# A change to a kernel

A Trainium2 kernel in Tile for eight cores. Each change is traced through the code before it is run; then its result is given, and at the end why.

## The inputs

From the reference program:

~~~python
D_MODEL = 1024
BATCH = 1
SEQ = 512
DEPTH = 1
MEM_LEN = 256
N_BRANCH = 3
MIX_W = D_MODEL // 2
CONV_K = 3
SB_HEADS = 8
SB_HEAD_DIM = MIX_W // SB_HEADS
SB_BLOCK = 128
RET_HEADS = 4
RET_HEAD_DIM = MIX_W // RET_HEADS
RET_CHUNK = 128
XA_HEADS = 4
XA_HEAD_DIM = D_MODEL // XA_HEADS
D_FF = 4 * D_MODEL
ROPE_BASE = 10000.0
EPS = 1e-6
SPLIT_POINTS = tuple(MIX_W * i for i in range(1, 11))
IN_COLS = 10 * MIX_W + N_BRANCH * D_MODEL
kernel_name = "hybrid_gated_conv_stickbreak_retention_block"
_drawn_inputs = setup_float32
def setup_float32(seed: int = 0) -> dict:
    key = jax.random.key(0)
    ks = jax.random.split(key, 20)
    f32 = jnp.float32
    def nrm(k, shape, scale):
        return jax.random.normal(k, shape, f32) * scale
    return {
        "x": nrm(ks[0], (BATCH, SEQ, D_MODEL), 1.0),
        "mem": nrm(ks[1], (BATCH, MEM_LEN, D_MODEL), 1.0),
        "norm_mix_g": 1.0 + nrm(ks[2], (DEPTH, D_MODEL), 0.02),
        "w_in": nrm(ks[3], (DEPTH, D_MODEL, IN_COLS), D_MODEL ** -0.5),
        "b_gate": nrm(ks[4], (DEPTH, N_BRANCH, D_MODEL), 0.02),
        "conv_w": nrm(ks[5], (DEPTH, CONV_K, MIX_W), CONV_K ** -0.5),
        "conv_b": nrm(ks[6], (DEPTH, MIX_W), 0.02),
        "ret_norm_g": 1.0 + nrm(ks[7], (DEPTH, MIX_W), 0.02),
        "w_branch": nrm(ks[8], (DEPTH, N_BRANCH, MIX_W, D_MODEL), MIX_W ** -0.5),
        "w_o": nrm(ks[9], (DEPTH, D_MODEL, D_MODEL), D_MODEL ** -0.5),
        "norm_xa_g": 1.0 + nrm(ks[10], (DEPTH, D_MODEL), 0.02),
        "norm_mem_g": 1.0 + nrm(ks[11], (DEPTH, D_MODEL), 0.02),
        "w_xq": nrm(ks[12], (DEPTH, D_MODEL, D_MODEL), D_MODEL ** -0.5),
        "w_xkv": nrm(ks[13], (DEPTH, D_MODEL, 2 * D_MODEL), D_MODEL ** -0.5),
        "w_xo": nrm(ks[14], (DEPTH, D_MODEL, D_MODEL), D_MODEL ** -0.5),
        "norm_mlp_g": 1.0 + nrm(ks[15], (DEPTH, D_MODEL), 0.02),
        "w_up": nrm(ks[16], (DEPTH, D_MODEL, D_FF), D_MODEL ** -0.5),
        "w_down": nrm(ks[17], (DEPTH, D_FF, D_MODEL), D_FF ** -0.5),
        "final_g": 1.0 + nrm(ks[18], (D_MODEL,), 0.02),
    }
def setup_float32(seed=0):
    import zlib
    import numpy as np
    out = dict(_drawn_inputs(seed))
    spreads = {}
    factors = {'b_gate': 8.0,
     'conv_b': 5.815,
     'ret_norm_g': 8.0,
     'norm_xa_g': 8.0,
     'norm_mem_g': 8.0,
     'norm_mlp_g': 9.959,
     'final_g': 8.51}
    for name, (base, spread) in spreads.items():
        noise = np.random.default_rng([zlib.crc32(name.encode()), seed]).standard_normal(out[name].shape)
        drawn = base * np.exp(spread * noise) if base else spread * noise
        out[name] = __import__('jax').numpy.asarray(drawn.astype(out[name].dtype))
    for name, factor in factors.items():
        out[name] = (out[name] * factor).astype(out[name].dtype)
    return out
def setup_inputs():
    return {k: jnp.asarray(v).astype(jnp.bfloat16) for k, v in setup_float32(0).items()}
~~~

## The kernel

This version passes the check below.

~~~python
import math
import numpy as np
import ml_dtypes
import concourse.bass as bass
from concourse import mybir
BF = mybir.dt.bfloat16
FH = mybir.dt.float16
F32 = mybir.dt.float32
AF = mybir.ActivationFunctionType
ALU = mybir.AluOpType
AX = mybir.AxisListType
G8 = [list(range(8))]
EPS = 1e-6
bf16 = ml_dtypes.bfloat16
def input_shard_spec():
    c = ("core_a", "core_b", "hbm")
    return {"w_up": (None, None, c), "w_down": (None, c, None), "w_xkv": (None, None, c)}
def _consts():
    pos = np.arange(512, dtype=np.float64)
    inv = 10000.0 ** (-np.arange(0, 128, 2, dtype=np.float64) / 128)
    ang = pos[:, None] * inv[None, :]
    cos = np.concatenate([np.cos(ang).T, np.cos(ang).T], 0)
    sin = np.concatenate([np.sin(ang).T, np.sin(ang).T], 0)
    sc = np.zeros((8, 128, 5))
    for c in range(8):
        h, p = c // 2, c % 2
        lg = math.log1p(-(2.0 ** (-5.0 - h)))
        sc[c] = np.array([lg, 128 * p * lg, -128 * p * lg, -128 * p, 128 * p])
    return np.concatenate([cos, sin], 1).astype(np.float16), sc.astype(np.float32)
def kernel(tc, ins, outs):
    nc = tc.nc
    out = outs[0]
    mm = nc.tensor.matmul
    pid = nc.sync.partition_id()
    hd = nc.sync.snap(pid // 2)
    gpid = nc.gpsimd.partition_id()
    ghd = nc.gpsimd.snap(gpid // 2)
    gpar = nc.gpsimd.snap(gpid % 2)
    tpid = nc.tensor.partition_id()
    tpar = nc.tensor.snap(tpid % 2)
    tisv = nc.tensor.snap(tpid // 4)
    vpid = nc.vector.partition_id()
    vpar = nc.vector.snap(vpid % 2)
    def qblk(par, b):
        return bass.ds(par * 128, 128) if b == 0 else bass.ds(par * -128 + 384, 128)
    nc.scalar.preload_act_table_set("natural_log_exp_and_others")
    tabs_np, sc_np = _consts()
    tdram = nc.inline_tensor(tabs_np, name="rtab")
    sdram = nc.inline_tensor(sc_np, name="stab")
    sbuf = tc.sbuf_pool(name="sb", bufs=1)
    psum = tc.psum_pool(name="ps", bufs=7)
    psumj = tc.psum_pool(name="psj", bufs=1)
    wkp = tc.sbuf_pool(name="wk", bufs=2)
    with sbuf as sb, psum as pp, psumj as ppj, wkp as wk:
        def PS(dt=F32, shape=None):
            if dt == F32:
                return pp.tile(shape or [128, 512], F32, tag="ps", name="ps")
            return pp.tile(shape or [128, 1024], dt, tag="ps", name="psb")
        share = dict(wb01="w16a", wxo="w16a", wo="w16b", wmlp="w16b", ya0="wrg", ya1="zz",  mt="mxt", h3a0="xt0", h3a1="xt1", rd0="wg",
                     ball0="wrq", ball1="wrk", tm0="sp0", tm1="a0", tm2="sig")
        share.update(pd0="hT0", pd1="hT1", x2s="cv", x20="og", rd2="wcch", sq30="tab", sq31="dec", sq32="u", t30="vrt", pd2="wsqk", ya2="wsvcb", xg3="wkv", osq="qk", cch="kT", sig="sp0", x21="rsd")
        def T(name, shape, dt=FH):
            return sb.tile(shape, dt, name=name, tag=share.get(name, name))
        dma = nc.sync.dma_start
        E3 = {mybir.EngineType.PE, mybir.EngineType.Activation, mybir.EngineType.DVE, mybir.EngineType.SP}
        def load(tile_, src, n=1):
            k, d = src.shape[1], src.shape[2]
            for c in range(k):
                for e in range(n):
                    w = d // n
                    dma(out=tile_[:, c, e * w:e * w + w], in_=src[:, c, e * w:e * w + w])
        xts = [T(f"xt{q}", [128, 2, 1024], BF) for q in range(2)]
        xr = ins["x"][0].rearrange("(i p) d -> p i d", p=128)
        ct = T("ct", [128, 960], BF)
        vrg = T("vrg", [8, 128], BF)
        for i in range(4):
            dma(out=xts[i // 2][:, i % 2, :], in_=xr[:, i, :])
        nc.scalar.dma_start(out=vrg[:], in_=ins["norm_mix_g"].rearrange("o (k p) -> (o k) p", p=128))
        csc = T("csc", [128, 5], F32)
        nc.scalar.dma_start(out=csc[:], in_=sdram[bass.ds(nc.scalar.partition_id(), 1), :, :].rearrange("o p f -> (o p) f"))
        o = 0
        cdict = {}
        for nme, w in [("ident", 128), ("rot", 128), ("sel", 64), ("negl", 128), ("neg1", 128), ("one", 128), ("strict", 128), ("negbig", 128)]:
            cdict[nme] = ct[:, o:o + w]
            o += w
        ident, rot, sel, negl, neg1, one, strict, negbig = [cdict[k] for k in ("ident", "rot", "sel", "negl", "neg1", "one", "strict", "negbig")]
        nc.vector.memset(ct[:, 0:320], 0.0)
        def sel_(dst, base, cm, step, op, fill):
            nc.gpsimd.affine_select(out=dst, in_=dst, pattern=[[step, dst.shape[1]]], compare_op=op, fill=fill, base=base, channel_multiplier=cm)
        sel_(ident, 0, 1, -1, ALU.not_equal, 1.0)
        vrow = T("vrow", [48, 128], BF)
        nc.gpsimd.memset(vrow[:], 0.0)
        vd = nc.gpsimd.dma_start
        for n, nm in enumerate(["norm_mem_g", "norm_xa_g", "norm_mlp_g"]):
            vd(out=vrow[8 * n + 8:8 * n + 16, :], in_=ins[nm].rearrange("o (k p) -> (o k) p", p=128))
        vd(out=vrow[32:40, :], in_=ins["final_g"].rearrange("(k p) -> k p", p=128))
        vd(out=vrow[40:43, :], in_=ins["b_gate"][0].rearrange("n (t p) -> (n t) p", p=128)[bass.ds(gpid * 3, 3), :])
        vd(out=vrow[43:44, :], in_=ins["ret_norm_g"].rearrange("o (h p) -> (o h) p", p=128)[bass.ds(ghd, 1), :])
        vd(out=vrow[44:47, 64:128], in_=ins["conv_w"][0][:, bass.ds(gpid * 64, 64)])
        vd(out=vrow[47:48, 64:128], in_=ins["conv_b"][:, bass.ds(gpid * 64, 64)])
        wr = ins["w_in"][0].rearrange("(k p) f -> p k f", p=128)
        wg = T("wg", [128, 8, 384], BF)
        wrq = T("wrq", [128, 8, 128], BF)
        wrk = T("wrk", [128, 8, 128], BF)
        wrg = T("wrg", [128, 8, 128], BF)
        wrv = T("wrv", [128, 8, 128], BF)
        wsqk = T("wsqk", [128, 8, 128], BF)
        wcch = T("wcch", [128, 8, 128], BF)
        wsvcb = T("wsvcb", [128, 8, 128], BF)
        tab = T("tab", [128, 2, 512])
        dec = T("dec", [128, 768])
        dma(out=wsqk[:, :, 0:64], in_=wr[:, :, bass.ds(pid * 64 + 512 * 3, 64)])
        dma(out=wsqk[:, :, 64:128], in_=wr[:, :, bass.ds(pid * 64 + 512 * 4, 64)])
        dma(out=wsvcb[:, :, 0:64], in_=wr[:, :, bass.ds(pid * 64 + 512 * 5, 64)])
        dma(out=wsvcb[:, :, 64:128], in_=wr[:, :, bass.ds(pid * 64, 64)])
        dma(out=wrv[:], in_=wr[:, :, bass.ds(hd * 128 + 512 * 8, 128)])
        dma(out=wrq[:], in_=wr[:, :, bass.ds(hd * 128 + 512 * 6, 128)])
        dma(out=wrk[:], in_=wr[:, :, bass.ds(hd * 128 + 512 * 7, 128)])
        dma(out=tab[:].rearrange("p a b -> p (a b)"), in_=tdram[:, :])
        dma(out=wg[:], in_=wr[:, :, bass.ds(pid * 384 + 5120, 384)])
        dma(out=wrg[:], in_=wr[:, :, bass.ds(hd * 128 + 512 * 9, 128)])
        dma(out=wcch[:, :, 0:64], in_=wr[:, :, bass.ds(pid * 64 + 512, 64)])
        dma(out=wcch[:, :, 64:128], in_=wr[:, :, bass.ds(pid * 64 + 1024, 64)])
        mt = T("mt", [128, 2, 1024], BF)
        dma(out=mt[:], in_=ins["mem"][0].rearrange("(i p) d -> p i d", p=128))
        zz = T("zz", [128, 2, 8, 256])
        wkv = T("wkv", [128, 8, 256], BF)
        kvr = ins["w_xkv"][0].rearrange("(k p) f -> p k f", p=128)
        for k in range(4):
            dma(out=wkv[:, 2 * k:2 * k + 2], in_=kvr[:, 2 * k:2 * k + 2])
        mT = zz[:, 1]
        wb01 = T("wb01", [128, 8, 1024], BF)
        wbr = ins["w_branch"][0]
        for q in range(2):
            for c in range(4):
                dma(out=wb01[64 * q:64 * q + 64, 2 * c:2 * c + 2], in_=wbr[1 - q].rearrange("(r p) d -> p r d", p=64)[:, 2 * c:2 * c + 2])
        wb2 = T("wb2", [128, 4, 1024], BF)
        load(wb2[:], wbr[2].rearrange("(r p) d -> p r d", p=128), 2)
        xo = T("xo", [64, 1024], BF)
        dma(out=xo[:], in_=ins["x"][0][bass.ds(pid * 64, 64), :])
        wo = T("wo", [128, 8, 1024], BF)
        wxq = T("wxq", [128, 8, 1024], BF)
        wxr = ins["w_xq"][0].rearrange("(k p) d -> p k d", p=128)
        wor = ins["w_o"][0].rearrange("(k p) d -> p k d", p=128)
        load(wo[:], wor, 2)
        junk = T("junk", [128, 512], BF)
        nc.vector.memset(junk[:], 0.0)
        nc.vector.memset(ct[:, 320:576], -1.0)
        nc.vector.memset(ct[:, 576:832], 1.0)
        nc.vector.memset(ct[:, 832:960], 0.0)
        sel_(sel, -64, 1, -1, ALU.not_equal, 1.0)
        sel_(strict, 0, -1, 1, ALU.is_gt, 0.0)
        sel_(negl, 0, 1, -1, ALU.is_ge, 0.0)
        sel_(rot[:, 0:64], -64, 1, -1, ALU.not_equal, -1.0)
        sel_(rot[:, 64:128], 0, 1, -1, ALU.not_equal, 1.0)
        sel_(negbig, 0, -1, 1, ALU.is_gt, -1e30)
        reld = [wk.tile([128, 128 * nj], FH, name=f"sm{b}", bufs=1) for b, nj in ((0, 2), (1, 4))]
        for b, nj in ((0, 2), (1, 4)):
            nc.gpsimd.iota(reld[b][:], pattern=[[-128, nj], [1, 128]], base=384 * b, channel_multiplier=-1, allow_small_or_imprecise_dtypes=True)
        gfb, gfc = T("gfb", [128, 256], BF), T("gfc", [64, 256], BF)
        for jq in range(4):
            for t_, n in ((gfb, 32), (gfc, 16)):
                vd(out=t_[n * jq:n * jq + n, :], in_=ins["final_g"][256 * jq:256 * jq + 256].unsqueeze(0).to_broadcast([n, 256]))
        jps = ppj.tile([128, 512], F32, name="jps")
        def warm(n):
            for _ in range(n):
                mm(jps[:], lhsT=junk[:, 0:128], rhs=junk[:], start=True, stop=True)
        idh = T("idh", [128, 128])
        nc.vector.tensor_copy(idh[:], ident)
        qsc = T("qsc", [128, 1], F32)
        nc.vector.memset(qsc[0:64, :], 0.125)
        nc.vector.memset(qsc[64:128, :], 1.0)
        epst = T("epst", [128, 1], F32)
        nc.vector.memset(epst[:], EPS)
        def st_sq(src, i, ss, rs):
            jk = wk.tile([128, 512], BF, name="sqj")
            jk2 = wk.tile([128, 512], BF, name="sqj2", bufs=1)
            nc.scalar.activation(jk[:], src[:, 0:512], AF.Square, accum_out=ss[:, i:i + 1])
            nc.vector.scalar_tensor_tensor(jk2[:], src[:, 512:1024], 1.0, src[:, 512:1024], ALU.mult, ALU.mult, accum_out=rs[:, i:i + 1])
        def st_add(i, ss, rs):
            nc.vector.tensor_tensor(rs[:, i:i + 1], rs[:, i:i + 1], ss[:, i:i + 1], ALU.add)
        def st_rs(i, ss, rs):
            nc.scalar.activation(rs[:, i:i + 1], rs[:, i:i + 1], AF.Ln, scale=1.0 / 1024, bias=epst[:])
            nc.scalar.activation(rs[:, i:i + 1], rs[:, i:i + 1], AF.Exp, scale=-0.5)
        def st_dg(i, rs, dg):
            nc.vector.tensor_scalar(dg[:], ident, rs[:, i:i + 1], None, ALU.mult)
        def evac(dst, src, g, k, e=None):
            if (k if e is None else e) % 2 == 0:
                nc.scalar.activation(dst, src, AF.Copy, scale=g[:, k:k + 1])
            else:
                nc.vector.tensor_scalar(dst, src, g[:, k:k + 1], None, ALU.mult)
        hTs = [T(f"hT{q}", [128, 4, 512]) for q in range(2)]
        hT = [hTs[k // 4][:, k % 4, :] for k in range(8)]
        xs = [xts[i // 2][:, i % 2, :] for i in range(4)]
        xss, xrs = T("xss", [128, 4], F32), T("xrs", [128, 4], F32)
        xdg = [T(f"xdg{i}", [128, 128]) for i in range(4)]
        def proj_k(ps, w, k):
            mm(ps, lhsT=w[:, k, :], rhs=hT[k], start=k == 0, stop=k == 7)
        def proj(w, m=128, ps=None):
            ps = PS()[0:m, :] if ps is None else ps
            for k in range(8):
                proj_k(ps, w, k)
            return ps
        def sig1(src, bias, N=512):
            y = wk.tile([128, N], F32, name="ge", bufs=3)
            if bias is None:
                nc.scalar.activation(y[:], src, AF.Exp, scale=-1.0)
            else:
                nc.scalar.activation(y[:], src, AF.Exp, scale=-1.0, bias=bias)
            nc.vector.tensor_scalar(y[:], y[:], 1e13, None, ALU.min)
            return y
        def sig2(dst, y):
            nc.scalar.activation(y[:], y[:], AF.Ln, bias=1.0)
            nc.scalar.activation(dst, y[:], AF.Exp, scale=-1.0)
        s64 = lambda ap: ap.rearrange("p (s r) -> p s r", s=8)
        vsb = T("vsb", [128, 4, 64])
        vrt = T("vrt", [128, 4, 128])
        vmean = T("vmean", [128, 4], F32)
        mss, mrs = T("mss", [128, 2], F32), T("mrs", [128, 2], F32)
        mdg = [T(f"mdg{i}", [128, 128]) for i in range(2)]
        br = T("br0", [128, 8, 64])
        brr = T("br1", [128, 8, 64])
        nc.gpsimd.memset(brr[:], 0.0)
        gs = [T(f"gs{t}", [128, 8, 64]) for t in range(3)]
        u = T("u", [128, 514])
        nc.vector.memset(u[64:128, 0:2], 0.0)
        W = [512 - 128 * i for i in range(4)]
        with tc.manual_schedule(engines=E3):
            warm(9)
            gp_ = PS(BF)
            nc.tensor.transpose(gp_[:, 0:8], vrg[:], ident[0:8, 0:8])
            g_mix = T("gmix", [128, 8], F32)
            tps = [PS() for _ in range(6)]
            def xmm(tp, i, k):
                mm(tp[:, 128 * i:128 * i + 128], lhsT=xs[i][:, 128 * k:128 * k + 128], rhs=xdg[i][:], start=True, stop=True)
            st = (xss, xrs)
            st_sq(xs[0], 0, *st)
            st_add(0, *st)
            st_sq(xs[1], 1, *st)
            st_rs(0, *st)
            st_add(1, *st)
            st_sq(xs[2], 2, *st)
            st_dg(0, xrs, xdg[0])
            st_rs(1, *st)
            st_add(2, *st)
            nc.vector.tensor_copy(g_mix[:], gp_[:, 0:8])
            for k in range(6):
                xmm(tps[k], 0, k)
            st_sq(xs[3], 3, *st)
            st_dg(1, xrs, xdg[1])
            st_rs(2, *st)
            st_add(3, *st)
            for k in range(6):
                xmm(tps[k], 1, k)
            st_dg(2, xrs, xdg[2])
            st_rs(3, *st)
            st_dg(3, xrs, xdg[3])
            for k in range(6):
                xmm(tps[k], 2, k)
            for k in range(6):
                xmm(tps[k], 3, k)
                evac(hT[k], tps[k][:], g_mix, k)
            for k in range(6, 8):
                tp = PS()
                for i in range(4):
                    xmm(tp, i, k)
                evac(hT[k], tp[:], g_mix, k)
            qkp, svp = PS(), PS()
            for k in range(4):
                proj_k(qkp[:], wsqk, k)
            for k in range(4, 8):
                proj_k(svp[:], wsvcb, k - 4)
                proj_k(qkp[:], wsqk, k)
            qk = T("qk", [128, 512])
            nc.scalar.activation(qk[:], qkp[:], AF.Copy, scale=qsc[:])
            dece = []
            for b in range(2):
                e_ = wk.tile([128, 512], F32, name="ge", bufs=3)
                nc.scalar.activation(e_[:, 0:256 + 256 * b], reld[b][:], AF.Exp, scale=csc[:, 0:1], bias=csc[:, 1 + b:2 + b])
                dece.append(e_)
            def decm(b):
                n = 256 + 256 * b
                nc.vector.scalar_tensor_tensor(dec[:, 256 * b:256 * b + n], reld[b][:], csc[:, 3 + b:4 + b], dece[b][:, 0:n], ALU.is_ge, ALU.mult)
            for k in range(4, 8):
                proj_k(svp[:], wsvcb, k)
            kps = PS()
            mm(kps[0:64, :], lhsT=sel, rhs=qk[:], start=True, stop=True)
            kT = T("kT", [64, 512])
            nc.vector.tensor_copy(kT[:], kps[0:64, :])
            decm(0)
            svcb = T("svcb", [128, 512])
            nc.scalar.activation(svcb[:], svp[:], AF.Copy)
            vp = PS().rearrange("p (i e) -> p i e", i=4)
            def vproj(i):
                for k in range(8):
                    mm(vp[:, i, :], lhsT=hT[k][:, 128 * i:128 * i + 128], rhs=wrv[:, k, :], start=k == 0, stop=k == 7)
            vproj(0)
            zt = [PS() for _ in range(3)]
            zps = [zt[0][:, 0:512], zt[1][:, 0:384], zt[2][:, 0:256], zt[1][:, 384:512]]
            sps, spt = [None] * 4, [None] * 4
            for i in reversed(range(4)):
                mm(zps[i], lhsT=kT[:, 128 * i:128 * i + 128], rhs=qk[0:64, 128 * i:512], start=i != 1, stop=False, skip_group_check=True)
            def sp1(i):
                t_ = wk.tile([128, 512], F32, name="sbt")
                nc.vector.tensor_scalar(t_[:, 0:W[i]], zps[i], 30.0, None, ALU.min)
                spt[i] = t_
            def sp2(i):
                t_ = spt[i]
                nc.scalar.activation(t_[:, 0:W[i]], t_[:, 0:W[i]], AF.Exp)
                nc.scalar.activation(t_[:, 0:W[i]], t_[:, 0:W[i]], AF.Ln, bias=1.0)
            def sp3(i):
                s_ = T(f"sp{i}", [128, W[i]])
                nc.vector.tensor_tensor(s_[:], zps[i], spt[i][:, 0:W[i]], ALU.max)
                nc.vector.tensor_tensor(s_[:, 0:128], s_[:, 0:128], strict, ALU.mult)
                sps[i] = s_
            def qproj(w):
                ps = PS()[:, 0:256]
                for k in range(8):
                    for b in range(2):
                        mm(ps[:, 128 * b:128 * b + 128], lhsT=w[:, k, :], rhs=hTs[k // 4][:, k % 4, qblk(tpar, b)], start=k == 0 and b == 0, stop=k == 7, skip_group_check=True)
                return ps
            def ropeA(p_, n, N):
                b_ = wk.tile([128, N], FH, name=f"rb{n}", bufs=1)
                nc.scalar.activation(b_[:], p_, AF.Copy, scale=1.0 if n == 0 else 128 ** -0.5)
                t2 = wk.tile([128, N], FH, name=f"rt2{n}", bufs=1)
                if n == 0:
                    for b in range(2):
                        nc.gpsimd.tensor_tensor(t2[:, 128 * b:128 * b + 128], b_[:, 128 * b:128 * b + 128], tab[:, 0, qblk(gpar, b)], ALU.mult)
                else:
                    nc.gpsimd.tensor_tensor(t2[:], b_[:], tab[:, 0, :], ALU.mult)
                return b_, t2
            def ropeB(b_, N):
                rp = PS()[:, 0:N]
                mm(rp, lhsT=rot, rhs=b_[:], start=True, stop=True)
                return rp
            def ropeC(rp, t2, n, N):
                t1 = wk.tile([128, N], FH, name=f"rt1{n}", bufs=1)
                if n == 0:
                    for b in range(2):
                        nc.vector.tensor_tensor(t1[:, 128 * b:128 * b + 128], rp[:, 128 * b:128 * b + 128], tab[:, 1, qblk(vpar, b)], ALU.mult)
                else:
                    nc.vector.tensor_tensor(t1[:], rp, tab[:, 1, :], ALU.mult)
                q_ = T(f"qr{n}", [128, N])
                nc.vector.tensor_tensor(q_[:], t1[:], t2[:], ALU.add)
                return q_
            def acc(i):
                z = zps[i]
                mm(z[:, 0:128], lhsT=ident, rhs=negbig, start=False, stop=False, skip_group_check=True)
                for j in reversed(range(i + 1, 4)):
                    mm(z[:, 128 * (j - i):W[i]], lhsT=neg1, rhs=sps[j][:], start=False, stop=False, skip_group_check=True)
                mm(z, lhsT=negl, rhs=sps[i][:], start=False, stop=True, skip_group_check=True)
            a_s = [T(f"a{i}", [128, W[i]]) for i in range(4)]
            def aexp(i):
                nc.scalar.activation(a_s[i][:], zps[i], AF.Exp)
            def gate_k(ps, t, k0, k1):
                for k in range(k0, k1):
                    mm(ps[:], lhsT=wg[:, k, 128 * t:128 * t + 128], rhs=hT[k], start=k == 0, stop=k == 7)
            def gate(t):
                ps = PS()
                for k in range(8):
                    mm(ps[:], lhsT=wg[:, k, 128 * t:128 * t + 128], rhs=hT[k], start=k == 0, stop=k == 7)
                return ps
            sp1(3)
            sp1(2)
            sp2(3)
            vproj(1)
            sp3(3)
            sp1(1)
            sp2(2)
            vproj(2)
            vproj(3)
            svt = PS()
            for i in range(4):
                mm(svt[:, 64 * i:64 * i + 64], lhsT=svcb[0:64, 128 * i:128 * i + 128], rhs=idh[0:64, 0:64], start=i == 0, stop=True, skip_group_check=True)
            mm(svt[:, 256:304], lhsT=vrow[:], rhs=ident[0:48, 0:48], start=False, stop=True, skip_group_check=True)
            sp3(2)
            sp1(0)
            sp2(1)
            sp3(1)
            sp2(0)
            nc.vector.reduce_sum(vmean[:], vp, axis=AX.X)
            nc.vector.scalar_tensor_tensor(vrt[:], vmean[:].unsqueeze(2).to_broadcast([128, 4, 128]), -1.0 / 128, vp, ALU.mult, ALU.add)
            nc.vector.tensor_copy(vsb[:].rearrange("p i e -> p (i e)"), svt[:, 0:256])
            rqp = qproj(wrq)
            vec = T("vec", [128, 48], F32)
            nc.vector.tensor_copy(vec[:], svt[:, 256:304])
            nb = T("nb", [128, 3], F32)
            nc.vector.tensor_scalar(nb[:], vec[:, 40:43], -1.0, None, ALU.mult)
            g_mem, g_xa, g_mlp, g_fin = [vec[:, 8 * n:8 * n + 8] for n in range(1, 5)]
            bq_, tq_ = ropeA(rqp, 0, 256)
            sp3(0)
            rkp = PS()
            for k in range(4):
                proj_k(rkp[:], wrk, k)
            rpq = ropeB(bq_, 256)
            for k in range(4, 8):
                proj_k(rkp[:], wrk, k)
            qr0 = ropeC(rpq, tq_, 0, 256)
            decm(1)
            acc(3)
            acc(2)
            bk_, tk_ = ropeA(rkp[:], 1, 512)
            nc.gpsimd.tensor_copy(zz[:, 0], wkv[:])
            aexp(3)
            aexp(2)
            acc(1)
            aexp(1)
            acc(0)
            rpk = ropeB(bk_, 512)
            aexp(0)
            qr1 = ropeC(rpk, tk_, 1, 512)
            def st_sqA(i):
                jk = wk.tile([128, 512], BF, name="sqj")
                nc.scalar.activation(jk[:], mt[:, i, 0:512], AF.Square, accum_out=mss[:, i:i + 1])
            def st_sqB(i):
                jk2 = wk.tile([128, 512], BF, name="sqj2", bufs=1)
                nc.vector.scalar_tensor_tensor(jk2[:], mt[:, i, 512:1024], 1.0, mt[:, i, 512:1024], ALU.mult, ALU.mult, accum_out=mrs[:, i:i + 1])
            g0 = PS()
            gate_k(g0, 0, 0, 6)
            st_sqA(0)
            st_sqA(1)
            st_sqB(0)
            sms = []
            for b, nj, c0 in ((0, 2, 0), (1, 4, 256)):
                s_ = PS()[:, 0:128 * nj]
                for j in range(nj):
                    mm(s_[:, 128 * j:128 * j + 128], lhsT=qr1[:, 128 * j:128 * j + 128], rhs=qr0[:, 128 * b:128 * b + 128], start=True, stop=True)
                sm = wk.tile([128, 128 * nj], FH, name=f"sm{b}", bufs=1)
                nc.vector.tensor_tensor(sm[:], s_, dec[:, c0:c0 + 128 * nj], ALU.mult)
                sms.append(sm)
            st_sqB(1)
            for i in range(2):
                st_add(i, mss, mrs)
            osb = PS()
            for i, a_ in enumerate(a_s):
                mm(osb[0:64, 128 * i:512], lhsT=vsb[:, i, :], rhs=a_[:], start=i == 0, stop=i == 3, skip_group_check=True)
            gate_k(g0, 0, 6, 8)
            y0 = sig1(g0[:], nb[:, 0:1])
            for i in range(2):
                st_rs(i, mss, mrs)
            rgp = qproj(wrg)
            yg = sig1(rgp, None, 256)
            oret = PS()[:, 0:256]
            for b, nj in ((0, 2), (1, 4)):
                for j in range(nj):
                    mm(oret[:, 128 * b:128 * b + 128], lhsT=vrt[:, j, :], rhs=sms[b][:, 128 * j:128 * j + 128], start=j == 0, stop=j == nj - 1)
            osq = T("osq", [128, 256], BF)
            nc.scalar.activation(osq[:], oret, AF.Square)
            sig2(gs[0][:].rearrange('p s r -> p (s r)'), y0)
            nc.vector.tensor_copy(br[0:64, :, :], s64(osb[0:64, :]))
            sig = T("sig", [128, 256])
            sig2(sig[:], yg)
            sg = T("sg", [128, 256])
            nc.vector.scalar_tensor_tensor(sg[:], rgp, vec[:, 43:44], sig[:], ALU.mult, ALU.mult)
            for i in range(2):
                st_dg(i, mrs, mdg[i])
            hi = slice(64, 128)
            ccp = PS()
            for k in range(5):
                proj_k(ccp[:], wcch, k)
            varp = PS()[:, 0:256]
            mm(varp, lhsT=one, rhs=osq[:], start=True, stop=True)
            for k in range(5, 8):
                proj_k(ccp[:], wcch, k)
            rsd = T("rsd", [128, 256], F32)
            nc.scalar.activation(rsd[:], varp, AF.Ln, scale=1.0 / 128, bias=epst[:])
            nc.scalar.activation(rsd[:], rsd[:], AF.Exp, scale=-0.5)
            cch = T("cch", [128, 512])
            nc.scalar.activation(cch[:], ccp, AF.Copy)
            og = T("og", [128, 256], F32)
            nc.vector.tensor_tensor(og[:], oret, sg[:], ALU.mult)
            g1 = PS()
            gate_k(g1, 1, 0, 8)
            chp = PS()
            mm(chp[64:128, :], lhsT=ident[:, 0:64], rhs=cch[:], start=True, stop=True)
            for b in range(2):
                ds_ = bass.ds(vpar * 2, 2) if b == 0 else bass.ds(vpar * -2 + 6, 2)
                bb = lambda ap: ap[:, 128 * b:128 * b + 128].rearrange("p (s r) -> p s r", s=2)
                nc.vector.tensor_tensor(brr[:, ds_, :], bb(og), bb(rsd), ALU.mult)
            ball = [T(f"ball{q}", [128, 8, 64]) for q in range(2)]
            def branch_exchange(q, b_):
                with tc.collective(replica_groups=G8, shared_outs=[ball[q][:]], sems=1, stream=f"b{q}") as cc:
                    n = cc.remote_dma_broadcast_einops(ball[q][:], b_[:], remote_sem=cc.sems[0], rearrange="R p S f -> S p R f")
                    cc.wait_inc(cc.sems[0], n, acquire=[ball[q][:]])
            branch_exchange(1, brr)
            nc.vector.tensor_tensor(u[hi, 2:514], chp[hi, :], cch[hi, :], ALU.mult)
            y1 = sig1(g1[:], nb[:, 1:2])
            cv = T("cv", [128, 512], F32)
            nc.vector.tensor_scalar(cv[hi, :], u[hi, 0:512], vec[hi, 44:45], vec[hi, 47:48], ALU.mult, ALU.add)
            nc.vector.scalar_tensor_tensor(cv[hi, :], u[hi, 1:513], vec[hi, 45:46], cv[hi, :], ALU.mult, ALU.add)
            nc.vector.scalar_tensor_tensor(cv[hi, :], u[hi, 2:514], vec[hi, 46:47], cv[hi, :], ALU.mult, ALU.add)
            mtp = []
            def mtr(k2):
                tp = PS().rearrange("p (k m) -> p k m", k=2)
                for kk in range(2):
                    k = 2 * k2 + kk
                    for i in range(2):
                        mm(tp[:, kk, 128 * i:128 * i + 128], lhsT=mt[:, i, 128 * k:128 * k + 128], rhs=mdg[i][:], start=True, stop=True)
                mtp.append(tp)
            def mev(k2):
                for k in (2 * k2, 2 * k2 + 1):
                    evac(mT[:, k, :], mtp[k2][:, k % 2, :], g_mem, k, k2 // 2)
            mtr(0)
            mtr(1)
            mev(0)
            sig2(gs[1][:].rearrange('p s r -> p (s r)'), y1)
            g2 = PS()
            gate_k(g2, 2, 0, 8)
            mtr(2)
            mtr(3)
            nc.vector.tensor_tensor(br[hi, :, :], s64(svcb[hi, :]), s64(cv[hi, :]), ALU.mult)
            y2_ = sig1(g2[:], nb[:, 2:3])
            bret = T("bret", [128, 4, 64])
            b2v = ball[1][:].rearrange("p (h e) r -> p h e r", e=2)
            nc.vector.tensor_tensor(bret[:], b2v[:, :, 0, :], b2v[:, :, 1, :], ALU.add)
            mev(1)
            sig2(gs[2][:].rearrange('p s r -> p (s r)'), y2_)
            mev(2)
            mev(3)
            gall = T("gall", [128, 8, 3, 64])
            with tc.collective(replica_groups=G8, shared_outs=[gall[:]], sems=3, stream="a") as cc:
                for t in range(3):
                    n = cc.remote_dma_broadcast_einops(gall[:, :, t, :], gs[t][:], remote_sem=cc.sems[t], rearrange="R p S f -> S p R f")
                for t in range(3):
                    cc.wait_inc(cc.sems[t], n, acquire=[gall[:]])
            ga = gall[:].rearrange("p r t f -> p (r t) f")
            branch_exchange(0, br)
        LN64 = math.log(64.0)
        bq = T("bq", [128, 1], F32)
        nc.vector.memset(bq[:], LN64 - math.log(16.0))
        b2 = T("b2", [128, 1], F32)
        nc.vector.memset(b2[:], LN64)
        gs64 = T("gs64", [128, 16], F32)
        nc.vector.tensor_scalar(gs64[:, 0:8], g_xa, 1.0 / 64, None, ALU.mult)
        nc.vector.tensor_scalar(gs64[:, 8:16], g_mlp, 1.0 / 64, None, ALU.mult)
        wxo = T("wxo", [128, 8, 1024], BF)
        wmlp = T("wmlp", [128, 8192], BF)
        wup = wmlp[:, 0:4096].rearrange("p (k d) -> p k d", k=8)
        wdn = wmlp[:, 4096:8192].rearrange("p (k d) -> p k d", k=4)
        H4 = [slice(0, 4), slice(4, 8)]
        def P4():
            return PS()[:, 0:256].rearrange("p (j r) -> p j r", j=4)
        def half(name, dt=FH, n=2):
            return [T(f"{name}{q}", [128, 4, 64], dt) for q in range(n)]
        def lin(w, src, order):
            ps = [P4(), P4()]
            for a in range(2):
                for j in range(8):
                    for n, k in enumerate(order[4 * a:4 * a + 4]):
                        mm(ps[j // 4][:, j % 4, :], lhsT=w[:, k, 128 * j:128 * j + 128], rhs=src[k], start=a == 0 and n == 0 and j % 4 == 0, stop=a == 1 and n == 3, skip_group_check=True)
            return ps
        with tc.manual_schedule(engines={mybir.EngineType.PE, mybir.EngineType.SP}):
            xoT = T("xoT", [128, 8, 64], BF)
            xp = PS(BF)
            for k in range(8):
                nc.tensor.transpose(xp[:, 64 * k:64 * k + 64], xo[:, 128 * k:128 * k + 128], ident[0:64, 0:64])
            nc.vector.tensor_copy(xoT[:].rearrange("p k r -> p (k r)"), xp[:, 0:512])
            kvp_ = PS()
            zf = zz[:].rearrange("p a k f -> p (a k f)")
            def kvproj(k):
                for i in range(2):
                    mm(kvp_[:, 256 * i:256 * i + 256], lhsT=zf[:, bass.ds(tisv * 2048 + 256 * k + 128 * i, 128)], rhs=zf[:, bass.ds(tisv * -2048 + 2048 + 256 * k, 256)], start=k == 0 and i == 0, stop=k == 7, skip_group_check=True)
            for k in range(4):
                kvproj(k)
            up = [None, None, [P4(), P4()]]
            for j in range(8):
                jc = slice(128 * j, 128 * j + 128)
                for h in range(4):
                    mm(up[2][j // 4][:, j % 4, :], lhsT=wb2[:, h, jc], rhs=bret[:, h, :], start=h == 0, stop=h == 3)
            for k in range(4, 7):
                kvproj(k)
            up[0], up[1] = [P4(), P4()], [P4(), P4()]
            for j in range(8):
                jc = slice(128 * j, 128 * j + 128)
                for r in range(8):
                    mm(up[0][j // 4][:, j % 4, :], lhsT=wb01[64:128, r, jc], rhs=ball[0][64:128, r, :], start=r == 0, stop=r == 7)
                    mm(up[1][j // 4][:, j % 4, :], lhsT=wb01[0:64, r, jc], rhs=ball[0][0:64, r, :], start=r == 0, stop=r == 7)
            kvproj(7)
            hold = T("hold", [1, 3, 64])
            dma(out=hold[:, 0, :], in_=gs[1][127:128, 7, :])
            load(wxq[:], wxr, 2)
            load(wxo[:], ins["w_xo"][0].rearrange("(k p) d -> p k d", p=128), 2)
            kvm = T("kvm", [128, 512])
            kv = T("kv", [128, 8, 2, 256])
            nc.scalar.activation(kvm[:], kvp_[:], AF.Copy)
            with tc.collective(replica_groups=G8, shared_outs=[kv[:]], sems=1, stream="c") as cc:
                n = cc.remote_dma_broadcast_einops(kv[:].rearrange("p r i f -> p r (i f)"), kvm[:], remote_sem=cc.sems[0], repeat="R p f -> S p R f")
                cc.wait_inc(cc.sems[0], n, acquire=[kv[:]])
            mg = half("mg")
            tm = [half(f"tm{n}_") for n in range(3)]
            def merge(n, hf):
                nc.vector.tensor_tensor(tm[n][hf][:], up[n][hf], ga[:, 8 * n + 4 * hf:8 * n + 4 * hf + 4, :], ALU.mult)
            merge(2, 0)
            merge(2, 1)
            for hf in range(2):
                merge(0, hf)
                nc.vector.tensor_tensor(tm[2][hf][:], tm[0][hf][:], tm[2][hf][:], ALU.add)
                merge(1, hf)
                nc.vector.tensor_tensor(mg[hf][:], tm[1][hf][:], tm[2][hf][:], ALU.add)
            y = lin(wo, [mg[k // 4][:, k % 4, :] for k in range(8)], range(8))
            load(wup, ins["w_up"][0].rearrange("(k p) d -> p k d", p=128))
            x1, xg, sq1 = half("x1", F32), half("xg"), half("sq1_", BF)
            for hf in range(2):
                nc.vector.tensor_tensor(x1[hf][:], y[hf], xoT[:, H4[hf], :], ALU.add)
                nc.vector.tensor_tensor(xg[hf][:], x1[hf][:], gs64[:, 4 * hf:4 * hf + 4].unsqueeze(2).to_broadcast([128, 4, 64]), ALU.mult)
                nc.scalar.activation(sq1[hf][:], x1[hf][:], AF.Square)
            warm(3)
            qp = lin(wxq, [xg[k // 4][:, k % 4, :] for k in range(8)], range(8))
            rsp = PS()
            for k in range(8):
                for hh in range(2):
                    mm(rsp[64 * hh:64 * hh + 64, 0:1], lhsT=sq1[k // 4][:, k % 4, :], rhs=one[:, 0:1], start=k == 0, stop=k == 7)
            rs1 = T("rs1", [128, 1], F32)
            nc.scalar.activation(rs1[:], rsp[:, 0:1], AF.Ln, scale=1.0 / 1024, bias=epst[:])
            nc.scalar.activation(rs1[:], rs1[:], AF.Exp, scale=-0.5, bias=bq[:])
            nrs1 = T("nrs1", [128, 1], F32)
            nc.vector.tensor_scalar(nrs1[:], rs1[:], -1.0, None, ALU.mult)
            qx = half("qx")
            nc.scalar.activation(qx[0][:], qp[0], AF.Copy)
            nc.vector.tensor_copy(qx[1][:], qp[1])
            warm(2)
            sc = [PS()[:, 0:256] for _ in range(2)]
            for hl in range(2):
                for dk in range(2):
                    for hh in range(2):
                        mm(sc[hl][64 * hh:64 * hh + 64, :], lhsT=qx[hh][:, 2 * hl + dk, :], rhs=kv[:, 2 * hh + hl, dk, :], start=dk == 0, stop=dk == 1)
            warm(6)
            mx, sm2, pe_, pT, ox = T("mx", [128, 2], F32), T("sm2", [128, 2], F32), [], [], []
            for hl in range(2):
                nc.vector.reduce_max(mx[:, hl:hl + 1], sc[hl], axis=AX.X)
                nc.vector.tensor_tensor(mx[:, hl:hl + 1], mx[:, hl:hl + 1], nrs1[:], ALU.mult)
                p_ = T(f"pe{hl}", [128, 256])
                nc.scalar.activation(p_[:], sc[hl], AF.Exp, scale=rs1[:], bias=mx[:, hl:hl + 1], accum_out=sm2[:, hl:hl + 1])
                nc.vector.reciprocal(sm2[:, hl:hl + 1], sm2[:, hl:hl + 1])
                nc.vector.tensor_scalar(p_[:], p_[:], sm2[:, hl:hl + 1], None, ALU.mult)
                pe_.append(p_)
            for hl in range(2):
                ptp = PS(FH)
                for m in range(2):
                    nc.tensor.transpose(ptp[:, 128 * m:128 * m + 128], pe_[hl][:, 128 * m:128 * m + 128], idh[:])
                t_ = T(f"pT{hl}", [128, 2, 128])
                nc.vector.tensor_copy(t_[:].rearrange("p a b -> p (a b)"), ptp[:, 0:256])
                pT.append(t_)
            for hl in range(2):
                op = P4()
                for hh in range(2):
                    for dk in range(2):
                        j = 4 * hh + 2 * hl + dk
                        for m in range(2):
                            mm(op[:, 2 * hh + dk, :], lhsT=kv[:, 4 + 2 * hh + hl, m, 128 * dk:128 * dk + 128], rhs=pT[hl][:, m, 64 * hh:64 * hh + 64], start=m == 0, stop=m == 1)
                o_ = T(f"ox{hl}", [128, 4, 64])
                nc.scalar.activation(o_[:], op, AF.Copy)
                ox.append(o_)
            warm(2)
            y2 = lin(wxo, [ox[(k // 2) % 2][:, 2 * (k // 4) + k % 2, :] for k in range(8)], [0, 1, 4, 5, 2, 3, 6, 7])
            x2, sq2 = half("x2", F32), half("sq2_", BF)
            xg3 = T("xg3", [128, 2, 8, 32])
            for hf in range(2):
                nc.vector.tensor_tensor(x2[hf][:], y2[hf], x1[hf][:], ALU.add)
                gb = gs64[:, 8 + 4 * hf:12 + 4 * hf].unsqueeze(2).to_broadcast([128, 4, 32])
                for q in range(2):
                    nc.vector.tensor_tensor(xg3[:, q, H4[hf], :], x2[hf][:, :, 32 * q:32 * q + 32], gb, ALU.mult)
                nc.scalar.activation(sq2[hf][:], x2[hf][:], AF.Square)
            x2s = T("x2s", [128, 2, 8, 32], F32)
            for hf in range(2):
                nc.scalar.activation(x2s[:, :, H4[hf], :], x2[hf][:].rearrange("p k (q c) -> p q k c", q=2), AF.Copy, scale=1.0 / 64)
            r2p = PS()
            for k in range(8):
                mm(r2p[:, 0:64], lhsT=one, rhs=sq2[k // 4][:, k % 4, :], start=k == 0, stop=k == 7)
            rs2 = T("rs2", [128, 2, 32], F32)
            nc.scalar.activation(rs2[:].rearrange("p q c -> p (q c)"), r2p[:, 0:64], AF.Ln, scale=1.0 / 1024, bias=epst[:])
            nc.scalar.activation(rs2[:], rs2[:], AF.Exp, scale=-1.0, bias=b2[:])
            h3a = [T(f"h3a{q}", [128, 8, 256]) for q in range(2)]
            with tc.collective(replica_groups=G8, shared_outs=[a_[:] for a_ in h3a], sems=2, stream="d") as cc:
                for q in range(2):
                    n = cc.remote_dma_broadcast_einops(h3a[q][:], xg3[:, q, :, :].rearrange("p k c -> p (k c)"), remote_sem=cc.sems[q], repeat="R p f -> S p R f")
                for q in range(2):
                    cc.wait_inc(cc.sems[q], n, acquire=[h3a[q][:]])
            dma(out=hold[:, 1, 0:32], in_=xg3[127:128, 1, 7, :])
            load(wdn, ins["w_down"][0].rearrange("(k p) d -> p k d", p=128), 2)
            warm(12)
            uu = [T(f"uu{q}", [128, 4, 256], BF) for q in range(2)]
            for q in range(2):
                hv = h3a[q][:].rearrange("p r (k c) -> p k r c", k=8)
                for f2 in range(2):
                    ps = PS()[:].rearrange("p (f n) -> p f n", f=2)
                    for ff in range(2):
                        f = 2 * f2 + ff
                        for k in range(8):
                            mm(ps[:, ff, :], lhsT=wup[:, k, 128 * f:128 * f + 128], rhs=hv[:, k], start=k == 0, stop=k == 7)
                    rl = wk.tile([128, 2, 256], FH, name="rl")
                    nc.scalar.activation(rl[:], ps, AF.Relu)
                    nc.vector.tensor_tensor(uu[q][:, 2 * f2:2 * f2 + 2, :], rl[:], rl[:], ALU.mult)
            pieces = [(0, 0, 32), (1, 0, 16), (1, 16, 16)]
            pd = [T(f"pd{i}", [128, 8, 8, n], BF) for i, (q, c0, n) in enumerate(pieces)]
            rd = [T(f"rd{i}", [128, 8, 8 * n], BF) for i, (q, c0, n) in enumerate(pieces)]
            with tc.collective(replica_groups=G8, shared_outs=[r_[:] for r_ in rd], sems=3, stream="e") as cc:
                incs = []
                for i, (q, c0, n) in enumerate(pieces):
                    for j2 in range(4):
                        ps = PS()[:, 0:16 * n].rearrange("p (j n) -> p j n", j=2)
                        for jj in range(2):
                            j = 2 * j2 + jj
                            for f in range(4):
                                mm(ps[:, jj, :], lhsT=wdn[:, f, 128 * j:128 * j + 128], rhs=uu[q][:, f, :].rearrange("p (r c) -> p r c", c=32)[:, :, c0:c0 + n], start=f == 0, stop=f == 3)
                        dv = pd[i][:, :, 2 * j2:2 * j2 + 2, :]
                        sv = ps.rearrange("p j (s c) -> p s j c", s=8)
                        if j2 % 2 == 0:
                            nc.scalar.activation(dv, sv, AF.Copy)
                        else:
                            nc.vector.tensor_copy(dv, sv)
                    incs.append(cc.remote_dma_broadcast_einops(rd[i][:], pd[i][:].rearrange("p s j c -> p s (j c)"), remote_sem=cc.sems[i], rearrange="R p S f -> S p R f"))
                for i in range(3):
                    cc.wait_inc(cc.sems[i], incs[i], acquire=[rd[i][:]])
            ya = [T(f"ya{i}", [4 * n, 8, 256], BF) for i, (q, c0, n) in enumerate(pieces)]
            yr = [T(f"yr{i}", [4 * n, 256], BF) for i, (q, c0, n) in enumerate(pieces)]
            with tc.collective(replica_groups=G8, shared_outs=[y_[:] for y_ in ya], sems=3, stream="f") as cc:
                incs = []
                for i, (q, c0, n) in enumerate(pieces):
                    if i:
                        warm(6)
                    x3 = T(f"x3{i}", [128, 2, 4, n])
                    t3 = T(f"t3{i}", [128, 8, n], F32)
                    sq3 = T(f"sq3{i}", [128, 8, 4, n], BF)
                    for hf in range(2):
                        sp = PS()[:, 0:4 * n]
                        for r in range(8):
                            mm(sp, lhsT=ident, rhs=rd[i][:, r, 4 * n * hf:4 * n * hf + 4 * n], start=r == 0, stop=r == 7)
                        nc.vector.tensor_tensor(t3[:, H4[hf], :], sp.rearrange("p (j c) -> p j c", j=4), rs2[:, q, c0:c0 + n].unsqueeze(1).to_broadcast([128, 4, n]), ALU.mult)
                        pv = lambda ap: ap.rearrange("p (a l) c -> p a l c", l=2)
                        xv = x3[:, :, 2 * hf:2 * hf + 2, :].rearrange("p l a c -> p a l c")
                        nc.vector.tensor_tensor(xv, pv(t3[:, H4[hf], :]), pv(x2s[:, q, H4[hf], c0:c0 + n]), ALU.add)
                        for a in range(2):
                            nc.scalar.activation(sq3[:, 4 * hf + 2 * a:4 * hf + 2 * a + 2], xv[:, a].unsqueeze(2).to_broadcast([128, 2, 4, n]), AF.Square)
                    tp = PS(FH)
                    for l in range(2):
                        nc.tensor.transpose(tp[0:4 * n, 128 * l:128 * l + 128], x3[:, l].rearrange("p a c -> p (a c)"), idh[:])
                    rp = PS()
                    for k in range(8):
                        mm(rp[0:4 * n, 0:1], lhsT=sq3[:, k].rearrange("p a c -> p (a c)"), rhs=one[:, 0:1], start=k == 0, stop=k == 7)
                    rs3 = T(f"rs3{i}", [4 * n, 1], F32)
                    nc.scalar.activation(rs3[:], rp[0:4 * n, 0:1], AF.Ln, scale=4.0, bias=epst[0:4 * n, :])
                    nc.scalar.activation(rs3[:], rs3[:], AF.Exp, scale=-0.5, bias=b2[0:4 * n, :])
                    nc.vector.scalar_tensor_tensor(yr[i][:], tp[0:4 * n, 0:256], rs3[:], (gfb if n == 32 else gfc)[:], ALU.mult, ALU.mult)
                    incs.append(cc.remote_dma_broadcast_einops(ya[i][:], yr[i][:], remote_sem=cc.sems[i], repeat="R p f -> S p R f"))
                for i in range(3):
                    cc.wait_inc(cc.sems[i], incs[i], acquire=[ya[i][:]])
            for i, (q, c0, n) in enumerate(pieces):
                for jq in range(4):
                    eng = nc.sync if i < 2 or jq % 2 == 0 else nc.scalar
                    r0 = 32 * q + c0
                    eng.dma_start(out=out[0].rearrange("(r p) d -> p r d", p=64)[r0:r0 + n, :, 256 * jq:256 * jq + 256], in_=ya[i][n * jq:n * jq + n, :, :])
~~~

## The check

Each version is built for the chip and then run in the instruction-level simulator with its race detector on. The run must end, and the outputs must be finite and agree with the reference within bounds. A version can fail by a data race, a semaphore race, a deadlock, NaN or inf, wrong values, a read of memory that it has not written, or a refusal by the build. The simulator fills memory that was never written with NaN and refuses most reads of bytes that still belong to an earlier tile. Tile gives a tile its slot at its first write; tiles of one tag take their slots in the order in which the code first writes them, while other ready work may be reordered; a deadlock over slots is found when the kernel is built.

## Change 1, to the kernel above

~~~diff
--- before.py
+++ after.py
@@ -157,10 +157,8 @@
         reld = [wk.tile([128, 128 * nj], FH, name=f"sm{b}", bufs=1) for b, nj in ((0, 2), (1, 4))]
         for b, nj in ((0, 2), (1, 4)):
             nc.gpsimd.iota(reld[b][:], pattern=[[-128, nj], [1, 128]], base=384 * b, channel_multiplier=-1, allow_small_or_imprecise_dtypes=True)
-        gfb, gfc = T("gfb", [128, 256], BF), T("gfc", [64, 256], BF)
-        for jq in range(4):
-            for t_, n in ((gfb, 32), (gfc, 16)):
-                vd(out=t_[n * jq:n * jq + n, :], in_=ins["final_g"][256 * jq:256 * jq + 256].unsqueeze(0).to_broadcast([n, 256]))
+        gfb = T("gfb", [128, 256], BF)
+        vd(out=gfb[:].rearrange("(c a) d -> c a d", a=4), in_=ins["final_g"].rearrange("(a d) -> a d", a=4).unsqueeze(0).to_broadcast([32, 4, 256]))
         jps = ppj.tile([128, 512], F32, name="jps")
         def warm(n):
             for _ in range(n):
@@ -692,7 +690,7 @@
                     nc.scalar.activation(rl[:], ps, AF.Relu)
                     nc.vector.tensor_tensor(uu[q][:, 2 * f2:2 * f2 + 2, :], rl[:], rl[:], ALU.mult)
             pieces = [(0, 0, 32), (1, 0, 16), (1, 16, 16)]
-            pd = [T(f"pd{i}", [128, 8, 8, n], BF) for i, (q, c0, n) in enumerate(pieces)]
+            pd = [T(f"pd{i}", [128, 8, 2, 4, n], BF) for i, (q, c0, n) in enumerate(pieces)]
             rd = [T(f"rd{i}", [128, 8, 8 * n], BF) for i, (q, c0, n) in enumerate(pieces)]
             with tc.collective(replica_groups=G8, shared_outs=[r_[:] for r_ in rd], sems=3, stream="e") as cc:
                 incs = []
@@ -703,13 +701,13 @@
                             j = 2 * j2 + jj
                             for f in range(4):
                                 mm(ps[:, jj, :], lhsT=wdn[:, f, 128 * j:128 * j + 128], rhs=uu[q][:, f, :].rearrange("p (r c) -> p r c", c=32)[:, :, c0:c0 + n], start=f == 0, stop=f == 3)
-                        dv = pd[i][:, :, 2 * j2:2 * j2 + 2, :]
+                        dv = pd[i][:, :, :, j2, :]
                         sv = ps.rearrange("p j (s c) -> p s j c", s=8)
                         if j2 % 2 == 0:
                             nc.scalar.activation(dv, sv, AF.Copy)
                         else:
                             nc.vector.tensor_copy(dv, sv)
-                    incs.append(cc.remote_dma_broadcast_einops(rd[i][:], pd[i][:].rearrange("p s j c -> p s (j c)"), remote_sem=cc.sems[i], rearrange="R p S f -> S p R f"))
+                    incs.append(cc.remote_dma_broadcast_einops(rd[i][:], pd[i][:].rearrange("p s l a c -> p s (l a c)"), remote_sem=cc.sems[i], rearrange="R p S f -> S p R f"))
                 for i in range(3):
                     cc.wait_inc(cc.sems[i], incs[i], acquire=[rd[i][:]])
             ya = [T(f"ya{i}", [4 * n, 8, 256], BF) for i, (q, c0, n) in enumerate(pieces)]
@@ -717,36 +715,31 @@
             with tc.collective(replica_groups=G8, shared_outs=[y_[:] for y_ in ya], sems=3, stream="f") as cc:
                 incs = []
                 for i, (q, c0, n) in enumerate(pieces):
-                    if i:
-                        warm(6)
-                    x3 = T(f"x3{i}", [128, 2, 4, n])
-                    t3 = T(f"t3{i}", [128, 8, n], F32)
-                    sq3 = T(f"sq3{i}", [128, 8, 4, n], BF)
-                    for hf in range(2):
+                    warm(2)
+                    x3 = T(f"x3{i}", [128, 2, n, 4])
+                    t3 = T(f"t3{i}", [128, 2, 4, n], F32)
+                    sq3 = T(f"sq3{i}", [128, 2, 4, n, 4], BF)
+                    xv = [x3[:, l].rearrange("p c a -> p a c") for l in range(2)]
+                    tp = PS(FH)
+                    for l in range(2):
                         sp = PS()[:, 0:4 * n]
                         for r in range(8):
-                            mm(sp, lhsT=ident, rhs=rd[i][:, r, 4 * n * hf:4 * n * hf + 4 * n], start=r == 0, stop=r == 7)
-                        nc.vector.tensor_tensor(t3[:, H4[hf], :], sp.rearrange("p (j c) -> p j c", j=4), rs2[:, q, c0:c0 + n].unsqueeze(1).to_broadcast([128, 4, n]), ALU.mult)
-                        pv = lambda ap: ap.rearrange("p (a l) c -> p a l c", l=2)
-                        xv = x3[:, :, 2 * hf:2 * hf + 2, :].rearrange("p l a c -> p a l c")
-                        nc.vector.tensor_tensor(xv, pv(t3[:, H4[hf], :]), pv(x2s[:, q, H4[hf], c0:c0 + n]), ALU.add)
-                        for a in range(2):
-                            nc.scalar.activation(sq3[:, 4 * hf + 2 * a:4 * hf + 2 * a + 2], xv[:, a].unsqueeze(2).to_broadcast([128, 2, 4, n]), AF.Square)
-                    tp = PS(FH)
+                            mm(sp, lhsT=ident, rhs=rd[i][:, r, 4 * n * l:4 * n * l + 4 * n], start=r == 0, stop=r == 7)
+                        nc.vector.tensor_tensor(t3[:, l], sp.rearrange("p (j c) -> p j c", j=4), rs2[:, q, c0:c0 + n].unsqueeze(1).to_broadcast([128, 4, n]), ALU.mult)
+                        nc.vector.tensor_tensor(xv[l], t3[:, l], x2s[:, q, l::2, c0:c0 + n], ALU.add)
+                        nc.scalar.activation(sq3[:, l], xv[l].unsqueeze(3).to_broadcast([128, 4, n, 4]), AF.Square)
                     for l in range(2):
-                        nc.tensor.transpose(tp[0:4 * n, 128 * l:128 * l + 128], x3[:, l].rearrange("p a c -> p (a c)"), idh[:])
+                        nc.tensor.transpose(tp[0:4 * n, 128 * l:128 * l + 128], x3[:, l].rearrange("p c a -> p (c a)"), idh[:])
                     rp = PS()
                     for k in range(8):
-                        mm(rp[0:4 * n, 0:1], lhsT=sq3[:, k].rearrange("p a c -> p (a c)"), rhs=one[:, 0:1], start=k == 0, stop=k == 7)
+                        mm(rp[0:4 * n, 0:1], lhsT=sq3[:, k // 4, k % 4].rearrange("p c a -> p (c a)"), rhs=one[:, 0:1], start=k == 0, stop=k == 7)
                     rs3 = T(f"rs3{i}", [4 * n, 1], F32)
                     nc.scalar.activation(rs3[:], rp[0:4 * n, 0:1], AF.Ln, scale=4.0, bias=epst[0:4 * n, :])
                     nc.scalar.activation(rs3[:], rs3[:], AF.Exp, scale=-0.5, bias=b2[0:4 * n, :])
-                    nc.vector.scalar_tensor_tensor(yr[i][:], tp[0:4 * n, 0:256], rs3[:], (gfb if n == 32 else gfc)[:], ALU.mult, ALU.mult)
+                    nc.vector.scalar_tensor_tensor(yr[i][:], tp[0:4 * n, 0:256], rs3[:], gfb[0:4 * n, :], ALU.mult, ALU.mult)
                     incs.append(cc.remote_dma_broadcast_einops(ya[i][:], yr[i][:], remote_sem=cc.sems[i], repeat="R p f -> S p R f"))
                 for i in range(3):
                     cc.wait_inc(cc.sems[i], incs[i], acquire=[ya[i][:]])
             for i, (q, c0, n) in enumerate(pieces):
-                for jq in range(4):
-                    eng = nc.sync if i < 2 or jq % 2 == 0 else nc.scalar
-                    r0 = 32 * q + c0
-                    eng.dma_start(out=out[0].rearrange("(r p) d -> p r d", p=64)[r0:r0 + n, :, 256 * jq:256 * jq + 256], in_=ya[i][n * jq:n * jq + n, :, :])
+                r0 = 32 * q + c0
+                dma(out=out[0].rearrange("(r p) (a d) -> (p a) r d", p=64, a=4)[4 * r0:4 * r0 + 4 * n], in_=ya[i][:])
~~~

### Trace

1. The hunks in order.
 - Constants: `gfb` and `gfc`, with eight DMAs, become one `gfb` [128,256] and one DMA; the tag `gfc` goes.
 - `pd` becomes [128,8,2,4,n].
 - `dv` and the flattening sent into `rd` follow that shape.
 - Last stage: `warm(2)` on every piece; `x3`, `t3` and `sq3` get new axis orders; the loop runs over l instead of hf; `tp` is named earlier.
 - `yr` is scaled with `gfb[0:4 * n, :]`.
 - Output: twelve DMAs on two queues become three on SP.

2. Tile sizes. `pd0` holds 8·2·4·32 = 2048 elements, as 8·8·32 did. `x3` has 8n, `t3` 8n and `sq3` 2·4·n·4 = 32n, all equal to the old counts. The shared tags `tab`, `dec`, `u` and `vrt` therefore keep their sizes, and SBUF shrinks by the 512 bytes per partition of `gfc`. Every remaining reader uses `gfb`; no `gfc` name is left.

3. Does the producer of `pd` put each block in the right place? `ps` is [128,2,8n] and `sv` is [128,8,2,n]. `dv = pd[i][:, :, :, j2, :]` is [128,8,2,n] with steps 8n, 4n, 1, so the shapes agree. Output block j = 2·j2+jj lands at l = jj, a = j2. At j2=0, blocks 0 and 1 go to (l,a) = (0,0) and (1,0); at j2=2, blocks 4 and 5 go to (0,2) and (1,2); at j2=3, blocks 6 and 7 go to (0,3) and (1,3). All eight blocks are written before the send. Sending `(l a c)` gives 8n per destination, matching `rd[i]`. Payload and increments are unchanged.

4. Last stage, sum over cores. `rd[i][:, r, 4 * n * l:4 * n * l + 4 * n]` is the (a c) range of one l: for n=32, columns 0–127, then 128–255. Eight identity matmuls accumulate with start at r=0 and stop at r=7. Each `sp` is a separate PS tile, so one group's start cannot clear another's partial sum. `t3[:, l]` is [128,4,n], and `rs2` is broadcast over a as before.

5. The residual is `x2s[:, q, l::2, c0:c0+n]`. For l=0 it takes k = 0,2,4,6, and for l=1 k = 1,3,5,7, four each, which is k = 2a+l, the block in `t3[:, l, a]`. For piece 2, q=1 and c0=16, columns 16–31. The add writes `xv[l]`, the view `p a c` of `x3[:, l]` stored `c a`. All three shapes are [128,4,n]. Only one input of the first multiply is in PSUM; the second add reads only SBUF.

6. Is `sq3` written in full before the matmuls? For each l the activation writes `sq3[:, l]` [128,4,n,4] from `xv[l]` with a last dim of step 0. That is partition plus three free dims on both sides, as in the old call. `sq3[:, k // 4, k % 4]` for k=0, 4, 7 is (0,0), (1,0), (1,3), each 4n contiguous columns ordered (c a). All eight features enter `rp`; row 4c+a gets the token sum for c, repeated for four a. That matches `rs3` [4n,1].

7. Transpose. `x3[:, l]` flattened `(c a)` is contiguous, 4n columns. Row 4c+a, column 128l+p of `tp` then holds feature 128(2a+l)+p = 256a+(128l+p). So `yr` row 4c+a is quarter a of token c. The two transposes are fp16 into the fp16 `tp`, with even unit-step runs; each is an overwrite, so the second clearing the bank's bits loses no data of the first.

8. PSUM slots. `tp` is named before the two `sp` tiles but first written after both, so it takes its slot then. At most two `sp`, `tp` and `rp` of one piece are needed together, four of seven. Each `sp` is released by one VectorE multiply that waits on nothing later. No circular wait appears. `warm(2)` writes only `jps`, on its own bank pool, which nothing reads; `junk` was set by a memset at the start. Fewer warm matmuls remove no semaphore wait.

9. Does `gfb` hold the right rows? Wanted: row 4c+a holds `final_g[256a:256a+256]`. The source [32,4,256] has steps 0, 256, 1, and the destination [32,4,256] is `gfb` split `(c a)`, so flat order gives exactly that. For n=16, rows 0–63 cover c=0..15, so the prefix read is right too.

10. The destination view has a non-leading dim that steps partitions. The Trainium skill's DMA page warns that the DGE takes partitions from dim 0 only, so such a view can mis-address. Taken literally, only rows 0, 4, 8, … would be written, and `gfb[0:4 * n, :]` would meet unwritten rows. Its example is `(k p) f -> p k f`, which reorders rows. Here steps 4 rows × 32 and 1 row × 4 nest exactly into 1 row × 128, the whole tile in its own order, so it can be expressed with dim 0 alone. Whether the builder folds it is not in the printed lines. This place stays open, leaning to the flat meaning; the failure it would cause is a read of unwritten bytes.

11. Output. `(r p) (a d) -> (p a) r d` has p step 1024 and a step 256 with a=4, so they fold to step 256. The slice [4r0, 4r0+4n) is 0–127, 128–191 and 192–255 for r0 = 0, 32, 48: disjoint and complete over 256. Row 4(r0+c)+a matches step 7, and `ya[i][:]` is [4n,8,256]. The acquire of `ya[i]` precedes the reads; all three DMAs on SP read different tiles and write different DRAM ranges.

12. Weighing. The reordering is consistent from `dv` to the output, sizes and sends are unchanged, and no race or slot cycle was found. The riskiest access is the `gfb` DMA of step 10, the only new one that splits partitions; its row order, set by `"(c a) d -> c a d"`, nests back into whole consecutive rows. The forecast is a pass, with that DMA as the main doubt: were it mis-addressed, unwritten rows would be met first.

Verdict before the run: it passes the check (chance of passing: 62 in 100).

### Result

The version read memory that it had not written, or went out of bounds.

~~~text
concourse.bass_interp.WorkerFailure: Worker process crashed during simulation: 1 (exit code 1), 2 (exit code 1), 3 (exit code 1), 4 (exit code 1), 5 (exit code 1), 6 (exit code 1), 7 (exit code 1), 8 (exit code 1)
Worker 1 raised ValueError: gfb_233: access pattern [[1024, 32], [1, 1024]] at element offset 0, with 2-byte elements, spans bytes [0, 2048) of each partition, counted from the tensor's first byte there, but the tensor's bytes there are [0, 512). On trn2 a run past the end does not wrap into the next partition: it lands on whatever is allocated after the tensor in the same one. Keep the access inside the tensor, or allocate one tensor that covers the whole range
(The other workers' errors are in this exception's `raised`, and on stderr.)
~~~

## Trying a fix

Step 10 names this fault, then leans away from it. In `[[1024, 32], [1, 1024]]`, 1024 is four 256-element rows; a and d fused into one run of 2048 bytes, against the tensor's 512. A repair must reach a through dim 0's start: one DMA per quarter.

~~~diff
--- before.py
+++ after.py
@@ -159,5 +159,6 @@
             nc.gpsimd.iota(reld[b][:], pattern=[[-128, nj], [1, 128]], base=384 * b, channel_multiplier=-1, allow_small_or_imprecise_dtypes=True)
         gfb = T("gfb", [128, 256], BF)
-        vd(out=gfb[:].rearrange("(c a) d -> c a d", a=4), in_=ins["final_g"].rearrange("(a d) -> a d", a=4).unsqueeze(0).to_broadcast([32, 4, 256]))
+        for a in range(4):
+            vd(out=gfb[:].rearrange("(c a) d -> c a d", a=4)[:, a, :], in_=ins["final_g"][256 * a:256 * a + 256].unsqueeze(0).to_broadcast([32, 256]))
         jps = ppj.tile([128, 512], F32, name="jps")
         def warm(n):
~~~

Each DMA now starts at row a, steps four rows in dim 0 and runs 256 elements, so every run ends inside its 512 bytes. Four quarters fill all 128 rows with row 4c+a holding quarter a. The new risk is the partition step of four; a lesser one is a fault in the reordered last stage that the crash hid. Both look small, since steps 3 to 7 hold by recount. Chance of passing: 88 in 100.

The patched version passed the check.

The pass confirms that the four DMAs keep inside the rows of `gfb` and that its values serve all three pieces; the patched version was not run on a chip. It cures the fault and gives up only the single load of `gfb`. "A repair must reach a through dim 0's start" is too strong: 32 DMAs of four consecutive rows each would also do. The output DMAs split rows on the DRAM side alone, so nothing more needs mending.

## Why change 1 failed

The rule that decides the case is on the Trainium skill's DMA page: the DGE takes the partition from dim 0 only and applies later steps inside that partition's row. Before the change, `t_[n * jq:n * jq + n, :]` named consecutive whole rows, with the partitions in dim 0 alone.

A run on a chip would go wrong too: the page reports, measured on trn2, that such a DMA builds and lands in unrelated SBUF bytes. Three of every four rows of `gfb` would also stay unwritten.

The trace in hindsight. Step 10 went wrong. It stated the rule and the failing view, then set it aside because "4 rows × 32 and 1 row × 4 nest exactly into 1 row × 128", leaning to a fold that no printed line makes. The source cannot fold the same way: `.unsqueeze(0).to_broadcast([32, 4, 256])` has steps 0, 256, 1, and the 0-step dim of 32 cannot merge with the dim of 4. Comparing the bytes of everything after dim 0 with one row would have shown the overrun beforehand.

The step's predicted symptom, a read of unwritten rows, was never reached: the write's own bounds error stopped the run first, though the result's one class covers both. Step 9's "flat order gives exactly that" rested on the same flat reading. Step 12 named this DMA as the riskiest access, yet forecast a pass. Its claims that the row order "nests back into whole consecutive rows" and that "unwritten rows would be met first" repeat the two errors of step 10. Steps 3, 5, 7 and 11, on which the new order rests, hold, and the other hunks stand unchanged in the patched version.

To carry over. When a DMA's SBUF-side view splits the partition axis so that a later dim steps rows, take the partitions from dim 0 alone and compare the bytes of the remaining dims with the tile's row; flat order is no defence.
